# A change to a kernel

A Trainium2 kernel in Tile. Each change is traced through the code before it is run; then its result is given, and at the end why.

## The inputs

From the reference program:

~~~python
D_MODEL = 2048
BATCH = 1
SEQ = 512
DEPTH = 1
GRID_W = 64
MIX_WIDTH = D_MODEL
MLA_HEADS = 8
MLA_NOPE = 128
MLA_ROPE = 64
MLA_V = 128
MLA_Q_RANK = 512
MLA_KV_RANK = 256
ROPE_THETA = 10000.0
NA_HEADS = 8
NA_HEAD_DIM = 128
NA_ROWS_MAX = 8
NA_COLS = 16
D_FF = 4 * D_MODEL
Q_BLOCK = 128
NORM_EPS = 1e-6
MLA_WIDTH = MLA_HEADS * MLA_V
NA_WIDTH = NA_HEADS * NA_HEAD_DIM
MLA_QK = MLA_NOPE + MLA_ROPE
IN_COLS = MLA_Q_RANK + MLA_KV_RANK + MLA_ROPE + 3 * NA_WIDTH
kernel_name = "hybrid_mla_natten_sqrelu_block"
_drawn_inputs = setup_inputs
def setup_inputs(seed: int = 0) -> dict:
    key = jax.random.key(seed)
    ks = jax.random.split(key, 20)
    f32 = jnp.float32
    def nrm(k, shape, scale):
        return jax.random.normal(k, shape, f32) * scale
    def gain(k, n):
        return 1.0 + 0.02 * jax.random.normal(k, (DEPTH, n), f32)
    return {
        "x": jax.random.normal(ks[0], (BATCH, SEQ, D_MODEL), f32),
        "attn_norm_g": gain(ks[1], D_MODEL),
        "w_in": nrm(ks[2], (DEPTH, D_MODEL, IN_COLS), D_MODEL ** -0.5),
        "q_norm_g": gain(ks[3], MLA_Q_RANK),
        "w_uq": nrm(ks[4], (DEPTH, MLA_Q_RANK, MLA_HEADS * MLA_QK), MLA_Q_RANK ** -0.5),
        "kv_norm_g": gain(ks[5], MLA_KV_RANK),
        "w_ukv": nrm(ks[6], (DEPTH, MLA_KV_RANK, MLA_HEADS * (MLA_NOPE + MLA_V)), MLA_KV_RANK ** -0.5),
        "na_rpb": nrm(ks[7], (DEPTH, NA_HEADS, 2 * NA_ROWS_MAX - 1, 2 * NA_COLS - 1), 0.5),
        "mla_out_norm_g": gain(ks[8], MLA_WIDTH),
        "na_out_norm_g": gain(ks[9], NA_WIDTH),
        "w_out": nrm(ks[10], (DEPTH, MIX_WIDTH, D_MODEL), MIX_WIDTH ** -0.5),
        "mlp_norm_g": gain(ks[11], D_MODEL),
        "w_ff1": nrm(ks[12], (DEPTH, D_MODEL, D_FF), D_MODEL ** -0.5),
        "w_ff2": nrm(ks[13], (DEPTH, D_FF, D_MODEL), (1.5 * D_FF) ** -0.5),
        "final_norm_g": 1.0 + 0.02 * jax.random.normal(ks[14], (D_MODEL,), f32),
    }
def setup_inputs(seed=0):
    import zlib
    import numpy as np
    out = dict(_drawn_inputs(seed))
    spreads = {}
    factors = {'q_norm_g': 5.861,
     'kv_norm_g': 3.314,
     'mla_out_norm_g': 5.713,
     'na_out_norm_g': 5.424,
     'mlp_norm_g': 4.31,
     'final_norm_g': 2.8}
    for name, (base, spread) in spreads.items():
        noise = np.random.default_rng([zlib.crc32(name.encode()), seed]).standard_normal(out[name].shape)
        drawn = base * np.exp(spread * noise) if base else spread * noise
        out[name] = __import__('jax').numpy.asarray(drawn.astype(out[name].dtype))
    for name, factor in factors.items():
        out[name] = (out[name] * factor).astype(out[name].dtype)
    return out
~~~

## The kernel

This version passes the check below. Parts that the changes do not touch are left out, as marked.

~~~python
from contextlib import ExitStack
import numpy as np
import concourse.bass as bass
import concourse.tile as tile
from concourse import mybir
from concourse.masks import make_identity
from concourse._compat import with_exitstack
F32 = mybir.dt.float32
F32R = mybir.dt.float32r
AF = mybir.ActivationFunctionType
ALU = mybir.AluOpType
AX = mybir.AxisListType
PSUM = bass.MemoryType.PSUM
P = 128
D = 2048
S = 512
NM = S // P
DFF = 8192
QR, KVR, RP = 512, 256, 64
NCC = QR + KVR + RP
H = 8
QK = 192
EPS = 1e-6
MLA_SCALE = QK ** -0.5
NA_SCALE = 128 ** -0.5
UNIT = 1024
CH = [512] + [1024] * 7 + [512]
NSP = 3
G_MLP, G_Q, G_KV, G_A, G_N, G_IN, G_END = 0, 16, 20, 22, 30, 38, 54
@with_exitstack
def block_kernel(ctx, tc, x, xT, w_c, w_ckv, w_qkv, w_uqn, w_uqr, w_ukv, rpb, gcols, w_out, w_ff1, w_ff2, w_ff2s, g_fin,
                 cs, mask, out):
    nc = tc.nc
    KD = D // P
    stacks = {}
    def open_pool(name, bufs=1, **kw):
        e = ExitStack()
        p = e.enter_context(tc.tile_pool(name=name, bufs=bufs, **kw))
        stacks[name] = e
        return p
    def close_pool(name):
        stacks.pop(name).close()
    const = open_pool("const", side="left")
# ... lines 44 to 46 left out
    def mmt(name):
        return ps_mm.tile([P, 512], F32, name=name, tag="mm", bufs=4)
    def sct(name):
        return ps_ax.tile([P, 512], F32, name=name, tag="sc", bufs=2)
# ... lines 51 to 54 left out
    def raw_unit(src, name):
        n = src.shape[-1]
        raw = wp.tile([P, UNIT], F32, name=name + "r", tag="raw", bufs=3)
        nc.sync.dma_start(out=raw[:, :n], in_=src)
        return raw[:, :n]
    def unit_bufs(name):
        return [wp.tile([P, UNIT], F32R, name=f"{name}{t}", tag=t, bufs=4) for t in ("hi", "lo")]
    def unit(src, k, name):
        raw = raw_unit(src, name)
        n = src.shape[-1]
        u = [t[:, :n] for t in unit_bufs(name)]
        split(u[0], u[1], raw)
        return [t.rearrange("p (k n) -> p k n", k=k) for t in u]
    def split(hi, lo, src, scale=None):
        if scale is None:
            nc.scalar.copy(hi, src)
            nc.vector.tensor_tensor(out=lo, in0=src, in1=hi.bitcast(F32), op=ALU.subtract)
        else:
            nc.scalar.activation(hi, src, AF.Copy, scale=scale)
            nc.vector.scalar_tensor_tensor(out=lo, in0=src, scalar=scale, in1=hi.bitcast(F32),
                                           op0=ALU.mult, op1=ALU.subtract)
    def mm3(ps, a, b, first, last):
        (ah, al), (bh, bl) = a, b
        nc.tensor.matmul(ps, ah, bh, start=first, stop=False)
        nc.tensor.matmul(ps, ah, bl, start=False, stop=False)
        nc.tensor.matmul(ps, al, bh, start=False, stop=last)
    def scaled_copy(i, dst, src, scale):
        if i % 2 == 0:
# ... lines 83 to 88 stand in the diff
    nc.gpsimd.memset(nhalf, -0.5)
    ones = const.tile([P, P], F32, name="ones")
    nc.gpsimd.memset(ones, 1.0)
# ... lines 92 to 216 stand in the diff
    bvar = (0, 1, 1, 2)
# ... lines 218 to 264 stand in the diff
            nc.vector.tensor_scalar(out=pd, in0=pd, scalar1=st[:, 2:3], scalar2=None, op0=ALU.mult)
            tp = trt(f"nt{h}_{i}")
# ... lines 267 to 281 stand in the diff
        else:
            nc.scalar.activation(sq, po, AF.Square)
            nc.gpsimd.tensor_tensor(out=ss, in0=ss, in1=sq, op=ALU.add)
        nc.scalar.dma_start(out=dst[h * P:(h + 1) * P, :], in_=og)
    def token_rstd(ss, col, name):
        t = trt(name)
        for m in range(NM):
# ... lines 289 to 346 stand in the diff
        return uq, unit(w_ukv[0, p], 2, f"wk{p}")
    def mla_qk(h, uq, u):
        h2 = h % 2
        pq = mmt(f"mq{h}")
        for k in range(4):
            mm3(pq, pair(uq, k, slice(h2 * P, (h2 + 1) * P)), tuple(c[:, k] for c in cq), k == 0, k == 3)
        qq = [att.tile([P, S], F32R, name=f"mqs{h}_{j}", tag=f"mq{j}", bufs=2) for j in range(2)]
        split(qq[0], qq[1], pq)
        pk = mmt(f"mk{h}")
        for k in range(2):
            mm3(pk, pair(u, k, slice(h2 * 256, h2 * 256 + 128)), tuple(c[:, k] for c in ckv), k == 0, k == 1)
        kk = [att.tile([P, S], F32R, name=f"mks{h}_{j}", tag=f"mk{j}", bufs=2) for j in range(2)]
        split(kk[0], kk[1], pk)
        return qq, kk
    def mla_v(p, u):
        v = [att.tile([P, NM, 256], F32R, name=f"mv{p}_{j}", tag=f"mv{j}", bufs=2) for j in range(2)]
        for m in range(NM):
            pv_ = mmt(f"mvp{p}_{m}")
# ... lines 365 to 369 left out
    def mla_attn(p, h2, q, k, v):
        h = 2 * p + h2
        po = pvt(f"mo{h}")
        for half in range(2):
            pT = [att.tile([P, NM, 256], F32R, name=f"mpt{h}_{half}_{j}", tag=f"mpt{j}", bufs=2) for j in range(2)]
            for qh in range(2):
# ... lines 376 to 381 left out
                st = att.tile([P, 4], F32, name=f"mst{h}_{i}", tag="mst", bufs=6)
                nc.vector.reduce_max(out=st[:, 0:1], in_=sp, axis=AX.X)
                nc.vector.tensor_scalar(out=st[:, 1:2], in0=st[:, 0:1], scalar1=-MLA_SCALE, scalar2=None, op0=ALU.mult)
                pb = att.tile([P, S], F32, name=f"mp{h}_{i}", tag="mp", bufs=3)
# ... lines 386 to 393 left out
            for b in range(NM):
                mm3(po[:, half * 256:(half + 1) * 256], tuple(t[:, b, h2 * P:(h2 + 1) * P] for t in v),
                    tuple(t[:, b] for t in pT), b == 0, b == NM - 1)
        finish_head(att, po, h, G_A, ssa, a_d, "a")
    wts, vs, qks = {}, {}, {}
    def mla_proj(h):
        p = h // 2
        if h % 2 == 0:
            wts[p] = mla_weights(p)
        qks[h] = mla_qk(h, *wts[p])
        if h % 2 == 0:
            vs[p] = mla_v(p, wts[p][1])
    mla_proj(0)
# ... lines 407 to 415 stand in the diff
        return [iop.tile([P, UNIT], F32R, name=f"{name}_{j}", tag=f"io{j}", bufs=4) for j in range(2)]
    def load_T(src, i, name):
        t = [v.rearrange("p (k n) -> p k n", k=2) for v in iot(f"{name}{i}")]
        raw = wp.tile([P, UNIT], F32, name=f"{name}{i}r", tag="raw", bufs=3)
        rv = raw.rearrange("p (k n) -> p k n", k=2)
        nc.sync.dma_start(out=rv, in_=src.rearrange("(h p) n -> p h n", p=P)[:, 2 * i:2 * i + 2, :])
        split(t[0], t[1], rv)
        return t
    def out_half(aT, koff, n, evac, after=None, before=None):
        ps = [mmt(f"wo{koff}_{n}_{m}") for m in range(NM)]
# ... lines 426 to 438 left out
    X = []
# ... lines 440 to 443 left out
    def swap_pools():
# ... lines 445 to 448 left out
        X.extend([xpool.tile([P, 512], F32, name=f"X{n}_{m}") for m in range(NM)] for n in range(4))
# ... lines 450 to 453 left out
        def ev(m, ps, n=n):
# ... lines 455 to 457 left out
    ops1 = open_pool("ops1", side="right")
    hrp = open_pool("hrp", side="right")
    hr = hrp.tile([P, 8, S], F32, name="hr")
    hs_ = [hrp.tile([P, S], F32, name=f"hs{m}") for m in range(NM)]
    x_d = [tc.dram_tile([S, 512], F32, name=f"x_d{n}") for n in range(4)]
    ssx = const.tile([P, NM, 4], F32, name="ssx")
    ST = 48
    A = {k: [None, None] for k in ("a11", "a12", "a22", "s1", "s2", "s3", "s4")}
    def opt(pool, nm, g):
        if pool is iop:
            A[nm][g] = [v.rearrange("p (k n) -> p k n", k=4) for v in iot(f"{nm}_{g}")]
# ... lines 469 to 476 stand in the diff
        lo_, hi_ = hr[:, 4 * g:4 * g + 4, :256], hr[:, 4 * g:4 * g + 4, 256:]
        if n < 2:
            for j in range(4):
                nc.scalar.activation(hr[:, 4 * g + j], t[j], AF.Copy, scale=gks[j])
            o = opt(pools, "a11", g)
            split(o[0], o[1], lo_)
            TT(lo_, lo_, hi_, ALU.subtract)
            o = opt(pools, "s3", g)
            split(o[0], o[1], lo_)
            return None
        o = opt(pools, "a12", g)
# ... lines 488 to 504 left out
        def rest(pool):
            o = opt(pool, "a22", g)
            for j in range(4):
                split(o[0][:, j], o[1][:, j], t[j][:, 256:], gks[j])
        return rest
    for n in range(4):
        def ev(m, ps, n=n):
# ... lines 512 to 534 left out
        if n == 3:
            close_pool("xpool")
            rk = open_pool("rk", side="left")
        rest = mix(n, t, *((ops1, ops1) if n < 3 else (iop, rk)))
        if n == 2:
            rest(ops1)
        for m in range(NM):
            jk = hs[m]
# ... lines 543 to 545 left out
    rest(vp)
    R2 = 32
    es = stat[:, ST + 8:ST + 8 + NM]
    nc.vector.reciprocal(out=es, in_=stat[:, ST:ST + NM])
    nc.vector.tensor_scalar(out=es, in0=es, scalar1=EPS, scalar2=None, op0=ALU.mult)
    nc.vector.reduce_sum(out=stat[:, R2:R2 + NM], in_=ssx, axis=AX.X)
    nc.vector.scalar_tensor_tensor(out=stat[:, R2:R2 + NM], in0=stat[:, R2:R2 + NM], scalar=1.0 / D, in1=es, op0=ALU.mult, op1=ALU.add)
    nc.vector.reciprocal(out=stat[:, R2:R2 + NM], in_=stat[:, R2:R2 + NM])
    NC_ = len(CH)
    home = [(c, q) for c in range(NC_) for q in range(CH[c] // 256)]
    f_d = [[tc.dram_tile([P, UNIT], F32, name=f"f_d{c}_{q}") for q in range(CH[c] // 256)] for c in range(NC_)]
# ... lines 557 to 570 stand in the diff
        if i == 0:
            return first[kh]
# ... lines 573 to 613 stand in the diff
            nc.scalar.activation(v[h], v[h], AF.Square)
        c, q = home[i]
        nc.scalar.dma_start(out=f_d[c][q], in_=vt)
        if strassen(c):
            a11, a21, a12, a22 = (vt[:, j * 256:(j + 1) * 256] for j in range(4))
            st = sb(vp, "sv", i, UNIT, 2)
            s1, s2, s3, s4 = (st[:, j * 256:(j + 1) * 256] for j in range(4))
            TT(s1, a21, a22, ALU.add)
            TT(s3, a11, a21, ALU.subtract)
            TT(s2, s1, a11, ALU.subtract)
# ... lines 624 to 630 stand in the diff
    fpool = open_pool("fpool", side="left")
    fsp = open_pool("fsp", side="left")
    sfp = open_pool("sfp", side="right")
    SF = [sfp.tile([P, 8, 2, 256], F32, name=f"SF{th}") for th in range(2)]
    def sf(m, n):
        return SF[m // 2][:, 2 * n:2 * n + 2, m % 2, :]
    F, SS = {}, {}
    def load_f(c, q):
        if q == 0:
# ... lines 640 to 645 left out
        if c == 0:
            raw = raw_unit(f_d[c][q], name)
        else:
            raw = fsp.tile([P, UNIT], F32, name=name + "r", tag="fr", bufs=2)
# ... lines 650 to 652 left out
    def load_s(c, q):
        if q == 0:
            SS[c] = []
        raw = fsp.tile([P, UNIT], F32, name=f"sr{c}_{q}", tag="fr", bufs=2)
# ... lines 657 to 672 left out
        ps = [f2t(f"f2_{c}_{n}_{m}") for m in range(NM)]
# ... lines 674 to 686 left out
    BLK = {"a11": 0, "a21": 1, "a12": 2, "a22": 3, "s1": 0, "s2": 1, "s3": 2, "s4": 3}
    def sprod(ps, c, a, b, first):
        kw = dict(skip_group_check=True)
        src = (F if a[0] == "a" else SS)[c]
        for mm in range(2):
# ... lines 692 to 701 left out
        nm = f"{c}_{j}"
# ... lines 703 to 714 left out
        b11, b21, b12, b22 = ld(0, 0), ld(1, 0), ld(0, 1), ld(1, 1)
        PX, PY, PZ = (half(f2t(f"s{x}{nm}")) for x in "xyz")
        t2 = fsp.tile([P, UNIT], F32, name=f"st2_{nm}", tag="st2", bufs=1)
# ... lines 718 to 743 left out
    for c in range(NC_ - 1):
        nf = [(load_f, c + 1, q) for q in range(CH[c + 1] // 256)]
        ns_ = [(load_s, c + 1, q) for q in range(4)] if strassen(c + 1) else []
        def pop(lst):
            if lst:
                f, *a = lst.pop(0)
                f(*a)
        todo = nf + ns_
        if strassen(c):
# ... lines 753 to 760 stand in the diff
        while todo:
            pop(todo)
        k0 += CH[c]
    close_pool("fsp")
    lpool = open_pool("lpool", side="left")
    gF = lpool.tile([P, D], F32, name="gF")
    nc.scalar.dma_start(out=gF, in_=g_fin.partition_broadcast(P))
    us = {}
    for n in range(4):
        for g in range(2):
            src = w_ff2[k0 // 256 + g, n]
            if n == 1:
                raw = raw_unit(src, f"wl{n}_{g}")
# ... lines 774 to 780 left out
            raw = raw_unit(src, f"wl{n}_{g}")
# ... lines 782 to 784 left out
    RF = 36
# ... lines 786 to 797 left out
        jk = lpool.tile([P, S], F32, name=f"fj{m}", tag="fj", bufs=1)
# ... lines 799 to 811 left out
        nc.vector.reduce_sum(out=r, in_=ssx[:, m], axis=AX.X)
# ... lines 813 to 823 left out
def _constants():
# ... lines 825 to 831 left out
    mask = np.zeros((P, 3, 256), np.float32)
    ql = np.arange(P)[:, None] // 8
    j = np.arange(256)[None, :] // 8
    for v, (col, kcol) in enumerate(((ql, j - 8), (16 + ql, 8 + j), (48 + ql, 40 + j))):
        st = np.clip(col - 8, 0, 48)
# ... lines 837 to 839 left out
def kernel(**inputs):
# ... lines 841 to 846 left out
    rp = np.zeros((H, 47, 15), np.float32)
    rp[:, 8:39, :] = rpb.transpose(0, 2, 1)
    cs, mask = _constants()
    xp = a["x"].reshape(8, 64, D).transpose(1, 0, 2).reshape(S, D)
    gcols = np.concatenate([cols(a[n][0]) for n in ("mlp_norm_g", "q_norm_g", "kv_norm_g", "mla_out_norm_g", "na_out_norm_g", "attn_norm_g")], axis=1)
    def pack(w, k, n):
        kk, nn = w.shape
        return w.reshape(kk // (k * P), k, P, nn // n, n).transpose(0, 3, 2, 1, 4).reshape(kk // (k * P), nn // n, P, k * n)
    w2, r0 = [], 0
    for ch in CH:
        w2.append(a["w_ff2"][0][r0:r0 + ch].reshape(ch // 256, 2, P, D).transpose(1, 0, 2, 3).reshape(ch, D))
# ... lines 858 to 866 stand in the diff
        "w_ff2": pack(w2, 2, 512), "w_ff2s": pack(w2[512:DFF - 512, :NSP * 512], 4, 256), "g_fin": a["final_norm_g"], "cs": cs, "mask": mask,
    }
    nc = bacc.Bacc("TRN2", target_bir_lowering=False, num_devices=1)
    arrays, args = {}, []
    for name, v in feeds.items():
        v = np.ascontiguousarray(v)
        arrays[f"in_{name}_dram"] = v
        args.append(nc.dram_tensor(f"in_{name}_dram", v.shape, mybir.dt.from_np(v.dtype), kind="ExternalInput").ap())
    args.append(nc.dram_tensor("out_0_dram", (S, D), F32, kind="ExternalOutput").ap())
# ... lines 876 to 880 left out
~~~

## The check

Each version is built for the chip and then run in the instruction-level simulator with its race detector on. The run must end, and the outputs must be finite and agree with the reference within bounds. A version can fail by a data race, a semaphore race, a deadlock, NaN or inf, wrong values, a read of memory that it has not written, or a refusal by the build. The simulator fills memory that was never written with NaN and refuses most reads of bytes that still belong to an earlier tile. Tile gives a tile its slot at its first write; tiles of one tag take their slots in the order in which the code first writes them, while other ready work may be reordered; a deadlock over slots is found when the kernel is built. The race detector takes semaphore waits and drains, with what follows from them, as order. Queue order serves between TensorE's matmuls and transposes, except in the row-tile case below; on another engine it does not order a compute instruction's write after an earlier compute instruction's read, whatever the distance. It also counts as data races, when nothing orders them, two engines on one PSUM bank and 32-partition quadrant, reads included; two matmuls from different row tiles of one tiling mode into one bank and quadrant; and two Pool instructions in which different Q7 cores both read or both write the same 16 partitions, the cores being counted from each operand's start partition. A wait on an engine's compute instruction covers its earlier compute instructions. Most reads of SBUF or PSUM bytes last written under another tensor's name are refused, padding included.

## Change 1, to the kernel above

~~~diff
--- before.py
+++ after.py
@@ -83,6 +83,8 @@
             nc.scalar.activation(dst, src, AF.Copy, scale=scale)
         else:
             nc.vector.tensor_scalar(out=dst, in0=src, scalar1=scale, scalar2=None, op0=ALU.mult)
+    def pair(u, k, cs_):
+        return tuple(t[:, k, cs_] for t in u)
     ident = const.tile([P, P], F32, name="ident")
     make_identity(nc, ident)
     nhalf = const.tile([P, 4], F32, name="nhalf")
@@ -92,125 +94,224 @@
     gc = const.tile([P, G_END], F32, name="gc")
     nc.scalar.dma_start(out=gc, in_=gcols)
     css = const.tile([P, 2, NM, RP // 2], F32, name="css")
-    stat = const.tile([P, 64], F32, name="stat")
+    stat = const.tile([P, 96], F32, name="stat")
     def rstd(dst, ss, n, cnt):
         nc.vector.tensor_scalar(out=dst, in0=ss, scalar1=1.0 / n, scalar2=EPS, op0=ALU.mult, op1=ALU.add)
         nc.gpsimd.tensor_tensor(out=dst, in0=dst, in1=nhalf[:, :cnt], op=ALU.pow)
     HR = RP // 2
-    qsp = open_pool("qsp", side="right")
-    cqp = open_pool("cqp", side="left")
-    cq = [cqp.tile([P, 4, S], F32R, name=f"cq{j}") for j in range(2)]
-    qst = [qsp.tile([P, S], F32R, name=f"qst{h}") for h in range(H)]
-    ckn = cqp.tile([P, NM, KVR + RP], F32, name="ckn")
-    krd = cqp.tile([P, NM, 2, RP], F32, name="krd")
-    rB = cqp.tile([P, S], F32, name="rB")
+    KH = KD // 2
+    SQ_, RQ_, SX, RX, SP, SS_ = 8, 12, 40, 4, 64, 68
     hpool = open_pool("hpool", side="right")
-    hT = [[hpool.tile([P, 2, S], F32R, name=f"hT{g}_{j}") for j in range(2)] for g in range(KD // 2)]
-    def hTk(k, ms):
-        return tuple(t[:, k % 2, ms] for t in hT[k // 2])
-    def pair(u, k, cs_):
-        return tuple(t[:, k, cs_] for t in u)
-    xT_v = xT.rearrange("(k p) t -> p k t", p=P)
-    SX, RX, SQ_, RQ_ = 40, 4, 8, 12
-    ln = open_pool("ln", side="right")
+    AT = [[hpool.tile([P, 3, 256], F32R, name=f"AT{k}_{j}") for j in range(2)] for k in range(KH)]
+    AS = [[hpool.tile([P, 4, 256], F32R, name=f"AS{k}_{j}") for j in range(2)] for k in range(KH)]
+    lat = open_pool("lat", side="left")
+    cn = lat.tile([P, NM, QR], F32, name="cn")
+    ckn = lat.tile([P, NM, KVR + RP], F32, name="ckn")
+    krd = lat.tile([P, NM, 2, RP], F32, name="krd")
+    jk = lat.tile([P, QR], F32, name="jk")
+    ln = open_pool("ln", side="left")
+    def square_sum(i, dst, src, junk):
+        nc.scalar.activation(junk, src, AF.Square, accum_out=dst)
+    def spread(name, col, ps):
+        for m in range(NM):
+            dg = ln.tile([P, P], F32, name=f"{name}{m}", tag="dg", bufs=2)
+            nc.vector.tensor_scalar(out=dg, in0=ident, scalar1=stat[:, col + m:col + m + 1], scalar2=None, op0=ALU.mult)
+            nc.tensor.matmul(ps[:, m * P:(m + 1) * P], ones, dg, start=True, stop=True)
+    xv = x.rearrange("(m p) n -> p m n", p=P)
+    xc = ln.tile([P, NM, 256], F32, name="xc", tag="xn", bufs=1)
+    nc.sync.dma_start(out=xc, in_=xv[:, :, :256])
+    rB = ln.tile([P, 4, 256], F32, name="rB")
+    for m in range(NM):
+        square_sum(m, stat[:, SP + m:SP + m + 1], xc[:, m], xc[:, m])
+    rstd(stat[:, SS_:SS_ + NM], stat[:, SP:SP + NM], 256, NM)
+    rt_ = mmt("rbt")
+    spread("dg", SS_, rt_)
+    rt2 = rt_.rearrange("p (h n) -> p h n", h=2)
+    nc.vector.tensor_copy(out=rB[:, 1:3], in_=rt2[:, 0:1].broadcast_to([P, 2, 256]))
+    nc.vector.tensor_copy(out=rB[:, 0:4:3], in_=rt2[:, 1:2].broadcast_to([P, 2, 256]))
     pcs = [mmt(f"pc{m}") for m in range(NM)]
-    for g in range(KD // 2):
-        xt = ln.tile([P, 2, S], F32, name=f"xt{g}", tag="xt", bufs=3)
-        nc.sync.dma_start(out=xt, in_=xT_v[:, 2 * g:2 * g + 2])
-        u = unit(w_c[g, 0], 2, f"wc{g}")
+    pks = [(sct, sct, trt, pvt)[m](f"pk{m}")[:, :KVR + RP] for m in range(NM)]
+    def TT(out, a, b, op):
+        nc.vector.tensor_tensor(out=out, in0=a, in1=b, op=op)
+    def sums(k, xt):
+        a21, a11, a12, a22 = (xt[:, b] for b in range(4))
+        TT(a22, a21, a22, ALU.add)
+        TT(a21, a11, a21, ALU.subtract)
+        TT(a11, a22, a11, ALU.subtract)
+        TT(a12, a12, a11, ALU.subtract)
+        split(AS[k][0], AS[k][1], xt)
+    pend = None
+    for k in range(KH):
+        xt = ln.tile([P, 4, 256], F32, name=f"xt{k}", tag="xt", bufs=4)
+        nc.sync.dma_start(out=xt, in_=xT[k].rearrange("p (b n) -> p b n", b=4))
+        u = unit(w_c[k, 0], 2, f"wc{k}")
+        u2 = unit(w_ckv[k, 0], 2, f"wk{k}")
         for j in range(2):
-            k = 2 * g + j
-            split(hT[g][0][:, j], hT[g][1][:, j], xt[:, j], gc[:, G_IN + k:G_IN + k + 1])
+            nc.vector.scalar_tensor_tensor(out=xt[:, 2 * j:2 * j + 2], in0=xt[:, 2 * j:2 * j + 2],
+                                           scalar=gc[:, G_IN + k + KH * j:G_IN + k + KH * j + 1],
+                                           in1=rB[:, 2 * j:2 * j + 2], op0=ALU.mult, op1=ALU.mult)
+        a21 = [ln.tile([P, 256], F32R, name=f"a21_{k}_{j}", tag=f"a21{j}", bufs=2) for j in range(2)]
+        split(AT[k][0], AT[k][1], xt[:, 1:4])
+        split(a21[0], a21[1], xt[:, 0])
+        if pend is not None:
+            sums(*pend)
+        pend = (k, xt)
+        xn = ln.tile([P, 1024], F32, name=f"xn{k}", tag="xn", bufs=1)
+        nc.sync.dma_start(out=xn, in_=x[(k // 2) * P:(k // 2 + 1) * P, (k % 2) * 1024:(k % 2 + 1) * 1024])
+        square_sum(k, stat[:, SX + k:SX + k + 1], xn, xn)
         for j in range(2):
-            k = 2 * g + j
             for m in range(NM):
-                mm3(pcs[m], hTk(k, slice(m * P, (m + 1) * P)), pair(u, j, slice(0, QR)), k == 0, k == KD - 1)
+                ms = slice(m % 2 * P, (m % 2 + 1) * P)
+                if j == 0 and m > 1:
+                    a = tuple(t[:, ms] for t in a21)
+                else:
+                    a = tuple(t[:, (m // 2 + 1 if j else 0), ms] for t in AT[k])
+                st, sp_ = k == 0 and j == 0, k == KH - 1 and j == 1
+                mm3(pcs[m], a, pair(u, j, slice(0, QR)), st, sp_)
+                mm3(pks[m], a, pair(u2, j, slice(0, KVR + RP)), st, sp_)
+    sums(*pend)
     nc.scalar.dma_start(out=css, in_=cs)
+    nc.vector.reduce_sum(out=stat[:, RX:RX + NM], in_=stat[:, SX:SX + 2 * NM].rearrange("p (m j) -> p m j", j=2), axis=AX.X)
+    r_ = stat[:, RX:RX + NM]
+    nc.vector.tensor_scalar(out=r_, in0=r_, scalar1=1.0 / D, scalar2=EPS, op0=ALU.mult, op1=ALU.add)
+    TT(r_, r_, stat[:, SS_:SS_ + NM], ALU.mult)
+    TT(r_, r_, stat[:, SS_:SS_ + NM], ALU.mult)
+    nc.gpsimd.tensor_tensor(out=r_, in0=r_, in1=nhalf[:, :NM], op=ALU.pow)
     for m in range(NM):
-        for j in range(2):
-            xn = ln.tile([P, 1024], F32, name=f"xn{m}_{j}", tag="xn", bufs=2)
-            nc.sync.dma_start(out=xn, in_=x[m * P:(m + 1) * P, j * 1024:(j + 1) * 1024])
-            nc.scalar.activation(xn, xn, AF.Square, accum_out=stat[:, SX + 2 * m + j:SX + 2 * m + j + 1])
-    nc.vector.reduce_sum(out=stat[:, RX:RX + NM], in_=stat[:, SX:SX + 2 * NM].rearrange("p (m j) -> p m j", j=2), axis=AX.X)
-    rstd(stat[:, RX:RX + NM], stat[:, RX:RX + NM], D, NM)
-    cns = []
+        scaled_copy(m, cn[:, m], pcs[m], stat[:, RX + m:RX + m + 1])
     for m in range(NM):
-        cn = ln.tile([P, QR], F32, name=f"cn{m}")
-        scaled_copy(m, cn, pcs[m], stat[:, RX + m:RX + m + 1])
-        cns.append(cn)
-    for m, cn in enumerate(cns):
-        jk = ln.tile([P, QR], F32, name=f"jq{m}", tag="jq", bufs=1)
-        nc.scalar.activation(jk, cn, AF.Square, accum_out=stat[:, SQ_ + m:SQ_ + m + 1])
-    rstd(stat[:, RQ_:RQ_ + NM], stat[:, SQ_:SQ_ + NM], QR, NM)
-    for m, cn in enumerate(cns):
-        nc.vector.tensor_scalar(out=cn, in0=cn, scalar1=stat[:, RQ_ + m:RQ_ + m + 1], scalar2=None, op0=ALU.mult)
-    for k in range(4):
-        t = (trt, sct, pvt, sct)[k](f"ct{k}")
-        for m, cn in enumerate(cns):
-            nc.tensor.transpose(t[:, m * P:(m + 1) * P], cn[:, k * P:(k + 1) * P], ident)
-        split(cq[0][:, k], cq[1][:, k], t, gc[:, G_Q + k:G_Q + k + 1])
-    rt_ = sct("rbt")
-    for m in range(NM):
-        dg = ln.tile([P, P], F32, name=f"dg{m}", tag="dg", bufs=2)
-        nc.vector.tensor_scalar(out=dg, in0=ident, scalar1=stat[:, RX + m:RX + m + 1], scalar2=None, op0=ALU.mult)
-        nc.tensor.matmul(rt_[:, m * P:(m + 1) * P], ones, dg, start=True, stop=True)
-    nc.vector.tensor_copy(out=rB, in_=rt_)
-    urs = []
-    for g in range(2):
-        raw = raw_unit(w_uqr[g, 0], f"wr{g}")
-        hi, lo = unit_bufs(f"wr{g}")
-        split(hi, lo, raw)
-        urs.append((hi, lo))
-    pr = []
-    for m in range(NM):
-        pt = sct(f"pr{m}")
-        for k in range(4):
-            mm3(pt, tuple(c[:, k, m * P:(m + 1) * P] for c in cq),
-                tuple(t[:, (k % 2) * 512:(k % 2 + 1) * 512] for t in urs[k // 2]), k == 0, k == 3)
-        pr.append(pt)
-    qrn = ln.tile([P, NM, H, 2, 2, HR], F32, name="qrn")
-    for m in range(NM):
-        pv_ = pr[m].rearrange("p (h d r) -> p h d r", h=H, d=2)
-        cb = css[:, 0, m].unsqueeze(1).broadcast_to([P, H, HR])
-        sb = css[:, 1, m].unsqueeze(1).broadcast_to([P, H, HR])
-        tt = [ln.tile([P, H, HR], F32, name=f"rt{m}_{j}", tag=f"rt{j}", bufs=1) for j in range(4)]
-        for j, (d, f) in enumerate(((0, cb), (1, sb), (0, sb), (1, cb))):
-            nc.vector.tensor_tensor(out=tt[j], in0=pv_[:, :, d], in1=f, op=ALU.mult)
-        nc.vector.tensor_tensor(out=qrn[:, m, :, 0, 0], in0=tt[0], in1=tt[1], op=ALU.subtract)
-        nc.vector.tensor_tensor(out=qrn[:, m, :, 0, 1], in0=tt[2], in1=tt[3], op=ALU.add)
-        nc.scalar.copy(qrn[:, m, :, 1], qrn[:, m, :, 0])
-    for h in range(H):
-        t = (pvt, trt)[h % 2](f"qt{h}")
-        for m in range(NM):
-            nc.tensor.transpose(t[:, m * P:(m + 1) * P],
-                                qrn[:, m, h].rearrange("p e d r -> p (e d r)"), ident)
-        nc.scalar.copy(qst[h], t)
-        lo = qst[h][RP:]
-        nc.vector.tensor_tensor(out=lo, in0=t[RP:], in1=lo.bitcast(F32), op=ALU.subtract)
+        scaled_copy(m + 1, ckn[:, m], pks[m], stat[:, RX + m:RX + m + 1])
+    rt_ = mmt("rhot")
+    spread("dh", RX, rt_)
     close_pool("ln")
     n_d = tc.dram_tile([P * H, S], F32, name="n_d")
     a_d = tc.dram_tile([P * H, S], F32, name="a_d")
     g_d = tc.dram_tile([8, H, 47, 8], F32, name="g_d")
     b_d = tc.dram_tile([P, H, 256], F32, name="b_d")
+    cq_d = tc.dram_tile([P, NM, QR], F32, name="cq_d")
+    ckv_d = tc.dram_tile([P, NM, KVR], F32, name="ckv_d")
+    kr_d = tc.dram_tile([P, NM, 2 * RP], F32, name="kr_d")
+    q_d, k_d, v_d = ([tc.dram_tile([P, 1024], F32, name=f"{t}_d{p}") for p in range(4)] for t in "qkv")
     for qr in range(8):
         nc.gpsimd.dma_start(out=g_d[qr], in_=rpb[:, :, 7 - qr:15 - qr])
     for ql in range(16):
         nc.gpsimd.dma_start(out=b_d[ql * 8:(ql + 1) * 8],
                             in_=g_d[:, :, 15 - ql:47 - ql, :].rearrange("q h c r -> q h (c r)"))
-    na = open_pool("na", side="right")
-    msk = na.tile([P, 3, 256], F32, name="msk")
-    nc.scalar.dma_start(out=msk, in_=mask)
+    def opB(nm, src):
+        u = unit_bufs(nm)
+        split(u[0], u[1], src)
+        return [t.rearrange("p (k n) -> p k n", k=8) for t in u]
+    def strassen_t(nm, getA, b, m1, tile, v, t2, mid=None):
+        def prod(ps, a, bop, first):
+            for kk in range(8):
+                ah, al = getA(a, kk)
+                bh, bl = (t[:, kk] for t in bop)
+                kw = dict(skip_group_check=True)
+                nc.tensor.matmul(ps, bh, ah, start=first and kk == 0, stop=False, **kw)
+                nc.tensor.matmul(ps, bh, al, start=False, stop=False, **kw)
+                nc.tensor.matmul(ps, bl, ah, start=False, stop=kk == 7, **kw)
+        b11, b21, b12, b22 = b
+        PX, PY, PZ = mmt(f"px{nm}")[:, :256], mmt(f"py{nm}")[:, :256], mmt(f"pz{nm}")[:, :256]
+        prod(PX, "a11", opB(f"ob11{nm}", b11), True)
+        u2, z5 = tile("u2", 256), tile("z5", 256)
+        nc.scalar.copy(m1, PX)
+        prod(PY, "a12", opB(f"ob21{nm}", b21), True)
+        if mid is not None:
+            mid()
+        TT(b11, b12, b11, ALU.subtract)
+        TT(t2, b22, b11, ALU.subtract)
+        prod(PX, "s2", opB(f"ot2{nm}", t2), False)
+        TT(v[0][:, :256], PY, m1, ALU.add)
+        nc.scalar.copy(u2, PX)
+        prod(PZ, "s1", opB(f"ot1{nm}", b11), True)
+        nc.scalar.copy(z5, PZ)
+        TT(b12, b22, b12, ALU.subtract)
+        prod(PX, "s3", opB(f"ot3{nm}", b12), False)
+        TT(v[1][:, 256:], PX, z5, ALU.add)
+        prod(PZ, "s4", opB(f"ob22{nm}", b22), False)
+        TT(v[1][:, :256], PZ, u2, ALU.add)
+        TT(t2, b21, t2, ALU.subtract)
+        prod(PX, "a22", opB(f"ot4{nm}", t2), False)
+        return PX
+    nap = open_pool("nap", side="right")
+    rho = nap.tile([P, S], F32, name="rho")
+    nc.vector.tensor_copy(out=rho, in_=rt_)
+    HA = {"a11": (0, AT), "a12": (1, AT), "a22": (2, AT), "s3": (0, AS), "s2": (1, AS), "s4": (2, AS), "s1": (3, AS)}
+    def getH(a, kk):
+        b, t = HA[a]
+        return tuple(w[:, b] for w in t[kk])
+    def latents():
+        for m in range(NM):
+            nc.scalar.activation(jk, cn[:, m], AF.Square, accum_out=stat[:, SQ_ + m:SQ_ + m + 1])
+        rstd(stat[:, RQ_:RQ_ + NM], stat[:, SQ_:SQ_ + NM], QR, NM)
+        for m in range(NM):
+            nc.scalar.activation(cn[:, m], cn[:, m], AF.Copy, scale=stat[:, RQ_ + m:RQ_ + m + 1])
+        for m in range(NM):
+            nc.scalar.activation(jk[:, :KVR], ckn[:, m, :KVR], AF.Square, accum_out=stat[:, 16 + m:17 + m])
+        rstd(stat[:, 20:24], stat[:, 16:20], KVR, NM)
+        for m in range(NM):
+            c = ckn[:, m, :KVR]
+            nc.scalar.activation(c, c, AF.Copy, scale=stat[:, 20 + m:21 + m])
+        kt_ = jk.rearrange("p (j m r) -> p j m r", j=4, m=NM)
+        x1, x2 = ckn[:, :, KVR:KVR + HR], ckn[:, :, KVR + HR:]
+        for j, (a, f) in enumerate(((x1, css[:, 0]), (x2, css[:, 1]), (x1, css[:, 1]), (x2, css[:, 0]))):
+            nc.vector.tensor_tensor(out=kt_[:, j], in0=a, in1=f, op=ALU.mult)
+        nc.vector.tensor_tensor(out=krd[:, :, 0, :HR], in0=kt_[:, 0], in1=kt_[:, 1], op=ALU.subtract)
+        nc.vector.tensor_tensor(out=krd[:, :, 0, HR:], in0=kt_[:, 2], in1=kt_[:, 3], op=ALU.add)
+        nc.scalar.copy(krd[:, :, 1], krd[:, :, 0])
+        nc.sync.dma_start(out=cq_d, in_=cn)
+        nc.sync.dma_start(out=ckv_d, in_=ckn[:, :, :KVR])
+        nc.sync.dma_start(out=kr_d, in_=krd.rearrange("p m d r -> p m (d r)"))
+    def na_proj(which, p, mid):
+        i = which * 4 + p
+        nm = f"_{which}{p}"
+        b = []
+        for nh in range(2):
+            for kh in range(2):
+                src = w_qkv[kh, 2 * i + nh]
+                if nh == 0:
+                    b.append(raw_unit(src, f"nb{kh}{nm}"))
+                else:
+                    t = nap.tile([P, UNIT], F32, name=f"nb{kh}1{nm}", tag="b1", bufs=2)
+                    nc.sync.dma_start(out=t, in_=src)
+                    b.append(t)
+        def tile(t, w):
+            return nap.tile([P, w], F32, name=f"n{t}{nm}", tag=t, bufs=1)
+        vt = nap.tile([P, 1024], F32, name=f"nv{nm}", tag="v", bufs=2)
+        v = [vt[:, h * 512:(h + 1) * 512] for h in range(2)]
+        PX = strassen_t(nm, getH, b, tile("m1", 256), tile, v, tile("t2", UNIT), mid)
+        if which < 2:
+            nc.scalar.copy(v[0][:, 256:], PX)
+            vv = vt.rearrange("p (h n) -> p h n", h=2)
+            TT(vv, vv, rho.unsqueeze(1).broadcast_to([P, 2, S]), ALU.mult)
+            nc.scalar.dma_start(out=(q_d, k_d)[which][p], in_=vt)
+            return None
+        nc.scalar.copy(v[0][:, 256:], PX)
+        def rest():
+            vn = nap.tile([P, NM, 256], F32, name=f"vn{p}", tag="v", bufs=2)
+            for g in range(2):
+                t = sct(f"vt{p}_{g}").rearrange("p (m h d) -> p m h d", m=2, h=2)
+                for mm in range(2):
+                    m = 2 * g + mm
+                    for h in range(2):
+                        nc.tensor.transpose(t[:, mm, h], v[h][:, m * P:(m + 1) * P], ident)
+                for mm in range(2):
+                    m = 2 * g + mm
+                    nc.scalar.activation(vn[:, m].rearrange("p (h d) -> p h d", h=2), t[:, mm], AF.Copy,
+                                         scale=stat[:, RX + m:RX + m + 1])
+            nc.scalar.dma_start(out=v_d[p], in_=vn.rearrange("p m d -> p (m d)"))
+        return rest
+    vT = [na_proj(2, 0, None)]
+    latents()
+    close_pool("lat")
+    na = open_pool("na", side="left")
     ssn = na.tile([P, S], F32, name="ssn")
-    pbs = []
-    for b in range(2):
-        widths = (256, 384, 384, 256)
-        pb = [na.tile([P, w], F32, name=f"pb{b}_{i}") for i, w in enumerate(widths)]
-        nc.gpsimd.memset(pb[0][:, 192:], 0.0)
-        nc.gpsimd.memset(pb[3][:, :64], 0.0)
-        for i in (1, 2):
-            nc.gpsimd.memset(pb[i][:, :64], 0.0)
-            nc.gpsimd.memset(pb[i][:, 320:], 0.0)
-        pbs.append(pb)
+    pbs = [na.tile([P, w], F32, name=f"pb{i}") for i, w in enumerate((256, 384, 384, 256))]
+    nc.gpsimd.memset(pbs[0][:, 192:], 0.0)
+    nc.gpsimd.memset(pbs[3][:, :64], 0.0)
+    for i in (1, 2):
+        nc.gpsimd.memset(pbs[i][:, :64], 0.0)
+        nc.gpsimd.memset(pbs[i][:, 320:], 0.0)
     doff = (0, 64, 64, 64)
     k0s = (0, 64, 192, 320)
     nks = (192, 256, 256, 192)
@@ -218,47 +319,28 @@
     boff = (64, 0, 0, 0)
     blk0 = (0, 0, 1, 2)
     nblk = (2, 3, 3, 2)
-    def na_proj(p):
-        vn = na.tile([P, NM, 256], F32, name=f"vn{p}", tag="vn", bufs=2)
-        qs, ks_ = [], []
-        for which, lst in ((0, qs), (1, ks_)):
-            pq = [mmt(f"nq{p}_{which}_{h}") for h in range(2)]
-            for g in range(4):
-                u = unit(w_qkv[g, which * 4 + p], 4, f"wq{p}_{which}_{g}")
-                for j in range(4):
-                    k = 4 * g + j
-                    for h in range(2):
-                        mm3(pq[h], pair(u, j, slice(h * P, (h + 1) * P)), hTk(k, slice(0, S)), k == 0, k == KD - 1)
-            for h in range(2):
-                t = na.tile([P, S], F32, name=f"qk{p}_{which}_{h}", tag=f"qk{which}", bufs=4)
-                nc.vector.tensor_tensor(out=t, in0=pq[h], in1=rB, op=ALU.mult)
-                lst.append(t)
-        pvs = [mmt(f"nv{p}_{m}") for m in range(NM)]
-        for g in range(4):
-            u = unit(w_qkv[g, 8 + p], 4, f"wv{p}_{g}")
-            for j in range(4):
-                k = 4 * g + j
-                for m in range(NM):
-                    mm3(pvs[m][:, :256], hTk(k, slice(m * P, (m + 1) * P)), pair(u, j, slice(0, 256)), k == 0, k == KD - 1)
-        for m in range(NM):
-            nc.scalar.activation(vn[:, m, :], pvs[m][:, :256], AF.Copy, scale=stat[:, RX + m:RX + m + 1])
-        return vn, qs, ks_
-    def na_attn(p, h2, vn, qT, kT):
-        h = 2 * p + h2
-        bt = na.tile([P, 256], F32, name=f"bt{h}", tag="bt", bufs=2)
+    def na_attn(h):
+        p, h2 = h // 2, h % 2
+        qT, kT = (na.tile([P, S], F32, name=f"n{t}{h}", tag=f"n{t}", bufs=1) for t in "qk")
+        vn = na.tile([P, NM, P], F32, name=f"nvn{h}", tag="nv", bufs=1)
+        nc.sync.dma_start(out=qT, in_=q_d[p][:, h2 * S:(h2 + 1) * S])
+        nc.sync.dma_start(out=kT, in_=k_d[p][:, h2 * S:(h2 + 1) * S])
+        nc.sync.dma_start(out=vn, in_=v_d[p].rearrange("p (m d) -> p m d", m=NM)[:, :, h2 * P:(h2 + 1) * P])
+        bt = na.tile([P, 256], F32, name=f"bt{h}", tag="bt", bufs=1)
         nc.sync.dma_start(out=bt, in_=b_d[:, h, :])
         bm = na.tile([P, 3, 256], F32, name=f"bm{h}", tag="bm", bufs=1)
-        nc.gpsimd.tensor_tensor(out=bm, in0=msk, in1=bt.unsqueeze(1).broadcast_to([P, 3, 256]), op=ALU.add)
+        nc.sync.dma_start(out=bm, in_=mask)
+        nc.gpsimd.tensor_tensor(out=bm, in0=bm, in1=bt.unsqueeze(1).broadcast_to([P, 3, 256]), op=ALU.add)
         po = pvt(f"no{h}")
         for i in range(4):
             nk, k0 = nks[i], k0s[i]
             sp = sct(f"ns{h}_{i}")
             nc.tensor.matmul(sp[:, :nk], qT[:, i * P:(i + 1) * P], kT[:, k0:k0 + nk], start=True, stop=True)
-            pb = pbs[h % 2][i]
+            pb = pbs[i]
             pd = pb[:, doff[i]:doff[i] + nk]
             nc.vector.scalar_tensor_tensor(out=pd, in0=sp[:, :nk], scalar=NA_SCALE,
                                            in1=bm[:, bvar[i], boff[i]:boff[i] + nk], op0=ALU.mult, op1=ALU.add)
-            st = na.tile([P, 3], F32, name=f"nst{h}_{i}", tag="nst", bufs=6)
+            st = na.tile([P, 3], F32, name=f"nst{h}_{i}", tag="nst", bufs=4)
             nc.vector.tensor_reduce(out=st[:, 0:1], in_=pd, axis=AX.X, op=ALU.max, negate=True)
             nc.scalar.activation(pd, pd, AF.Exp, bias=st[:, 0:1], scale=1.0, accum_out=st[:, 1:2])
             nc.vector.reciprocal(out=st[:, 2:3], in_=st[:, 1:2])
@@ -267,15 +349,15 @@
             nb = nblk[i]
             for b in range(nb):
                 nc.tensor.transpose(tp[:, b * P:(b + 1) * P], pb[:, b * P:(b + 1) * P], ident)
-            pT = na.tile([P, 384], F32, name=f"npt{h}_{i}", tag="npt", bufs=3)
+            pT = na.tile([P, 384], F32, name=f"npt{h}_{i}", tag="npt", bufs=2)
             nc.scalar.copy(pT[:, :nb * P], tp[:, :nb * P])
             for b in range(nb):
-                nc.tensor.matmul(po[:, i * P:(i + 1) * P], vn[:, blk0[i] + b, h2 * P:(h2 + 1) * P],
+                nc.tensor.matmul(po[:, i * P:(i + 1) * P], vn[:, blk0[i] + b],
                                  pT[:, b * P:(b + 1) * P], start=(b == 0), stop=(b == nb - 1))
-        finish_head(na, po, h, G_N, ssn, n_d, "n")
-    def finish_head(pool, po, h, goff, ss, dst, tag):
+        finish_head(na, po, h, G_N, ssn, n_d, "n", 1)
+    def finish_head(pool, po, h, goff, ss, dst, tag, bufs=2):
         sq = pool.tile([P, S], F32, name=f"{tag}sq{h}", tag="fsq", bufs=1)
-        og = pool.tile([P, S], F32, name=f"{tag}og{h}", tag="fog", bufs=2)
+        og = pool.tile([P, S], F32, name=f"{tag}og{h}", tag="fog", bufs=bufs)
         nc.scalar.activation(og, po, AF.Copy, scale=gc[:, goff + h:goff + h + 1])
         if h == 0:
             nc.scalar.activation(ss, po, AF.Square)
@@ -289,58 +371,85 @@
             nc.tensor.matmul(t[:, m:m + 1], ss[:, m * P:(m + 1) * P], ones[:, :1], start=True, stop=True)
         nc.vector.tensor_scalar(out=stat[:, col:col + NM], in0=t[:, :NM], scalar1=1.0 / (H * P), scalar2=EPS, op0=ALU.mult, op1=ALU.add)
         nc.gpsimd.tensor_tensor(out=stat[:, col:col + NM], in0=stat[:, col:col + NM], in1=nhalf[:, :NM], op=ALU.pow)
-    prev = None
+    RN, RA, R2, RF = 24, 28, 32, 36
+    mid = vT[0]
     for p in range(4):
-        cur = na_proj(p)
-        if prev is not None:
+        for which in (2, 0, 1):
+            if (p, which) != (0, 2):
+                mid = na_proj(which, p, mid)
+        if p > 0:
             for h2 in range(2):
-                na_attn(p - 1, h2, prev[0], prev[1][h2], prev[2][h2])
-        prev = cur
-    for h2 in range(2):
-        na_attn(3, h2, prev[0], prev[1][h2], prev[2][h2])
-    RN, RA, R2, RF = 24, 28, 32, 36
-    token_rstd(ssn, RN, "rn")
-    close_pool("na")
-    pcs = [mmt(f"pk{m}") for m in range(NM)]
-    for g in range(KD // 2):
-        u = unit(w_ckv[g, 0], 2, f"wck{g}")
-        for j in range(2):
-            k = 2 * g + j
-            for m in range(NM):
-                mm3(pcs[m][:, :KVR + RP], hTk(k, slice(m * P, (m + 1) * P)), pair(u, j, slice(0, KVR + RP)),
-                    k == 0, k == KD - 1)
+                na_attn(2 * p - 2 + h2)
+    close_pool("nap")
     close_pool("hpool")
-    att = open_pool("att", side="right")
-    prj = open_pool("prj", side="right")
-    ckv = [prj.tile([P, 2, S], F32R, name=f"ckv{j}") for j in range(2)]
-    krh = att.tile([P, S], F32R, name="krh")
-    krl = att.tile([RP, S], F32R, name="krl")
+    qsp = open_pool("qsp", side="right")
+    qst = [qsp.tile([P, S], F32R, name=f"qst{h}") for h in range(H)]
+    krh = qsp.tile([P, S], F32R, name="krh")
+    krl = qsp.tile([RP, S], F32R, name="krl")
+    cq = [qsp.tile([P, 4, S], F32R, name=f"cq{j}") for j in range(2)]
+    ckv = [qsp.tile([P, 2, S], F32R, name=f"ckv{j}") for j in range(2)]
+    ln = open_pool("ln", side="right")
+    cn = ln.tile([P, NM, QR], F32, name="cnl")
+    ckn = ln.tile([P, NM, KVR], F32, name="cknl")
+    krs = ln.tile([P, NM, 2 * RP], F32, name="krs")
+    nc.sync.dma_start(out=cn, in_=cq_d)
+    nc.sync.dma_start(out=ckn, in_=ckv_d)
+    nc.sync.dma_start(out=krs, in_=kr_d)
+    for k in range(4):
+        t = (trt, pvt)[k % 2](f"ct{k}")
+        for m in range(NM):
+            nc.tensor.transpose(t[:, m * P:(m + 1) * P], cn[:, m, k * P:(k + 1) * P], ident)
+        split(cq[0][:, k], cq[1][:, k], t, gc[:, G_Q + k:G_Q + k + 1])
+    urs = []
+    for g in range(2):
+        raw = raw_unit(w_uqr[g, 0], f"wr{g}")
+        hi, lo = unit_bufs(f"wr{g}")
+        split(hi, lo, raw)
+        urs.append((hi, lo))
+    pr = []
     for m in range(NM):
-        scaled_copy(m, ckn[:, m], pcs[m][:, :KVR + RP], stat[:, RX + m:RX + m + 1])
-    for m in range(NM):
-        jk = prj.tile([P, KVR], F32, name=f"jkv{m}", tag="jkv", bufs=1)
-        nc.scalar.activation(jk, ckn[:, m, :KVR], AF.Square, accum_out=stat[:, 16 + m:17 + m])
-    rstd(stat[:, 20:24], stat[:, 16:20], KVR, NM)
-    for m in range(NM):
-        c = ckn[:, m, :KVR]
-        nc.vector.tensor_scalar(out=c, in0=c, scalar1=stat[:, 20 + m:21 + m], scalar2=None, op0=ALU.mult)
-    kt_ = prj.tile([P, 4, NM, HR], F32, name="kt_")
-    x1, x2 = ckn[:, :, KVR:KVR + HR], ckn[:, :, KVR + HR:]
-    for j, (a, f) in enumerate(((x1, css[:, 0]), (x2, css[:, 1]), (x1, css[:, 1]), (x2, css[:, 0]))):
-        nc.vector.tensor_tensor(out=kt_[:, j], in0=a, in1=f, op=ALU.mult)
-    nc.vector.tensor_tensor(out=krd[:, :, 0, :HR], in0=kt_[:, 0], in1=kt_[:, 1], op=ALU.subtract)
-    nc.vector.tensor_tensor(out=krd[:, :, 0, HR:], in0=kt_[:, 2], in1=kt_[:, 3], op=ALU.add)
-    nc.scalar.copy(krd[:, :, 1], krd[:, :, 0])
+        pt = (mmt, sct)[m % 2](f"pr{m}")
+        for k in range(4):
+            mm3(pt, tuple(c[:, k, m * P:(m + 1) * P] for c in cq),
+                tuple(t[:, (k % 2) * 512:(k % 2 + 1) * 512] for t in urs[k // 2]), k == 0, k == 3)
+        pr.append(pt)
     for k in range(2):
-        t = sct(f"kt{k}")
+        t = (trt, pvt)[k](f"kt{k}")
         for m in range(NM):
             nc.tensor.transpose(t[:, m * P:(m + 1) * P], ckn[:, m, k * P:(k + 1) * P], ident)
         split(ckv[0][:, k], ckv[1][:, k], t, gc[:, G_KV + k:G_KV + k + 1])
     t = trt("krt")
     for m in range(NM):
-        nc.tensor.transpose(t[:, m * P:(m + 1) * P], krd[:, m].rearrange("p d r -> p (d r)"), ident)
+        nc.tensor.transpose(t[:, m * P:(m + 1) * P], krs[:, m], ident)
     nc.scalar.copy(krh, t)
     nc.vector.tensor_tensor(out=krl, in0=t[:RP], in1=krh[:RP].bitcast(F32), op=ALU.subtract)
+    qrn = ln.tile([P, NM, H, 2, 2, HR], F32, name="qrn")
+    for m in range(NM):
+        pv_ = pr[m].rearrange("p (h d r) -> p h d r", h=H, d=2)
+        cb = css[:, 0, m].unsqueeze(1).broadcast_to([P, H, HR])
+        sb_ = css[:, 1, m].unsqueeze(1).broadcast_to([P, H, HR])
+        tt = [ln.tile([P, H, HR], F32, name=f"rt{m}_{j}", tag=f"rt{j}", bufs=1) for j in range(4)]
+        for j, (d, f) in enumerate(((0, cb), (1, sb_), (0, sb_), (1, cb))):
+            nc.vector.tensor_tensor(out=tt[j], in0=pv_[:, :, d], in1=f, op=ALU.mult)
+        nc.vector.tensor_tensor(out=qrn[:, m, :, 0, 0], in0=tt[0], in1=tt[1], op=ALU.subtract)
+        nc.vector.tensor_tensor(out=qrn[:, m, :, 0, 1], in0=tt[2], in1=tt[3], op=ALU.add)
+        nc.scalar.copy(qrn[:, m, :, 1], qrn[:, m, :, 0])
+    def rope_T():
+        for h in range(H):
+            t = (pvt, trt)[h % 2](f"qt{h}")
+            for m in range(NM):
+                nc.tensor.transpose(t[:, m * P:(m + 1) * P],
+                                    qrn[:, m, h].rearrange("p e d r -> p (e d r)"), ident)
+            nc.scalar.copy(qst[h], t)
+            lo = qst[h][RP:]
+            nc.vector.tensor_tensor(out=lo, in0=t[RP:], in1=lo.bitcast(F32), op=ALU.subtract)
+    na_attn(6)
+    rope_T()
+    close_pool("ln")
+    na_attn(7)
+    token_rstd(ssn, RN, "rn")
+    close_pool("na")
+    att = open_pool("att", side="right")
     ssa = att.tile([P, S], F32, name="ssa")
     def mla_weights(p):
         uq = unit(w_uqn[0, p], 4, f"wq{p}")
@@ -407,9 +516,6 @@
     for h in range(H):
         if h + 1 < H:
             mla_proj(h + 1)
-        else:
-            close_pool("prj")
-            close_pool("cqp")
         mla_attn(h // 2, h % 2, *qks[h], vs[h // 2])
     iop = open_pool("iop", side="left")
     def iot(name):
@@ -469,8 +575,6 @@
         else:
             A[nm][g] = [pool.tile([P, 4, 256], F32R, name=f"{nm}_{g}_{j}") for j in range(2)]
         return A[nm][g]
-    def TT(out, a, b, op):
-        nc.vector.tensor_tensor(out=out, in0=a, in1=b, op=op)
     def mix(n, t, pools, pool4):
         g = n % 2
         gks = [gc[:, G_MLP + 4 * n + j:G_MLP + 4 * n + j + 1] for j in range(4)]
@@ -557,14 +661,6 @@
     s_d = [[tc.dram_tile([P, UNIT], F32, name=f"s_d{c}_{q}") for q in range(CH[c] // 256)] for c in range(NC_)]
     def strassen(c):
         return 0 < c < NC_ - 1
-    def prod(ps, a, b, first):
-        for kk in range(8):
-            ah, al = (t[:, kk % 4] for t in A[a][kk // 4])
-            bh, bl = (t[:, kk] for t in b)
-            kw = dict(skip_group_check=True)
-            nc.tensor.matmul(ps, bh, ah, start=first and kk == 0, stop=False, **kw)
-            nc.tensor.matmul(ps, bh, al, start=False, stop=False, **kw)
-            nc.tensor.matmul(ps, bl, ah, start=False, stop=kk == 7, **kw)
     def blk(i, kh, nh):
         if nh == 0:
             return raw_unit(w_ff1[kh, 2 * i], f"b{kh}0_{i}")
@@ -573,41 +669,16 @@
         b = rk.tile([P, UNIT], F32, name=f"b{kh}1_{i}", tag=f"b{kh}1", bufs=2)
         nc.sync.dma_start(out=b, in_=w_ff1[kh, 2 * i + 1])
         return b
-    def opB(nm, src):
-        u = unit_bufs(nm)
-        split(u[0], u[1], src)
-        return [t.rearrange("p (k n) -> p k n", k=8) for t in u]
     def sb(pool, nm, i, w, bufs):
         return pool.tile([P, w], F32, name=f"{nm}_{i}", tag=nm, bufs=bufs)
-    def pair_a(i):
-        b11 = blk(i, 0, 0)
-        PX = mmt(f"px{i}")[:, :256]
-        prod(PX, "a11", opB(f"ob11_{i}", b11), True)
-        m1 = sb(rk, "m1", i, 256, 1)
-        return b11, PX, m1
-    def pair_b(i, b11, PX, m1):
-        b21, b12, b22 = blk(i, 1, 0), blk(i, 0, 1), blk(i, 1, 1)
-        PY, PZ = mmt(f"py{i}")[:, :256], sct(f"pz{i}")[:, :256]
-        u2, z5 = sb(rk, "u2", i, 256, 1), sb(rk, "z5", i, 256, 1)
+    def getA(a, kk):
+        return tuple(t[:, kk % 4] for t in A[a][kk // 4])
+    def ff1_pair(i):
+        b = [blk(i, kh, nh) for nh in range(2) for kh in range(2)]
         vt = sb(vp, "v", i, UNIT, 2)
         v = [vt[:, h * 512:(h + 1) * 512] for h in range(2)]
         t2 = sb(rk, "t2", i, UNIT, 1) if i else wp.tile([P, UNIT], F32, name="t2_0", tag="raw", bufs=3)
-        nc.scalar.copy(m1, PX)
-        prod(PY, "a12", opB(f"ob21_{i}", b21), True)
-        TT(b11, b12, b11, ALU.subtract)
-        TT(t2, b22, b11, ALU.subtract)
-        prod(PX, "s2", opB(f"ot2_{i}", t2), False)
-        TT(v[0][:, :256], PY, m1, ALU.add)
-        nc.scalar.copy(u2, PX)
-        prod(PZ, "s1", opB(f"ot1_{i}", b11), True)
-        nc.scalar.copy(z5, PZ)
-        TT(b12, b22, b12, ALU.subtract)
-        prod(PX, "s3", opB(f"ot3_{i}", b12), False)
-        TT(v[1][:, 256:], PX, z5, ALU.add)
-        prod(PZ, "s4", opB(f"ob22_{i}", b22), False)
-        TT(v[1][:, :256], PZ, u2, ALU.add)
-        TT(t2, b21, t2, ALU.subtract)
-        prod(PX, "a22", opB(f"ot4_{i}", t2), False)
+        PX = strassen_t(f"_{i}", getA, b, sb(rk, "m1", i, 256, 1), lambda t, w: sb(rk, t, i, w, 1), v, t2)
         nc.scalar.activation(v[0][:, 256:], PX, AF.Relu)
         for h in (1, 0):
             nc.scalar.activation(v[h], v[h], AF.Relu)
@@ -624,7 +695,7 @@
             TT(s4, a12, s2, ALU.subtract)
             nc.sync.dma_start(out=s_d[c][q], in_=st)
     for i in range(DFF // 256):
-        pair_b(i, *pair_a(i))
+        ff1_pair(i)
     close_pool("rk")
     close_pool("vp")
     close_pool("ops1")
@@ -753,8 +824,7 @@
             for j in range(NSP):
                 spair(c, j, no_hook)
         def late():
-            pop(todo)
-            if strassen(c):
+            for _ in range(2):
                 pop(todo)
         for n in range(NSP if strassen(c) else 0, 4):
             plain(c, n, k0, late)
@@ -858,9 +928,12 @@
         r0 += ch
     w2 = np.concatenate(w2)
     w_in, w_uq = a["w_in"][0], a["w_uq"][0].reshape(QR, H, QK)
+    kperm = np.arange(D).reshape(2, D // 256, P).transpose(1, 0, 2).reshape(-1)
+    xh = xp.T.reshape(2, D // 256, P, S)
+    xh = np.concatenate([xh[0][:, :, S // 2:], xh[0][:, :, :S // 2], xh[1]], axis=2)
     feeds = {
-        "x": xp, "xT": xp.T,
-        "w_c": pack(w_in[:, :QR], 2, QR), "w_ckv": pack(w_in[:, QR:NCC], 2, KVR + RP), "w_qkv": pack(w_in[:, NCC:], 4, 256),
+        "x": xp, "xT": xh,
+        "w_c": pack(w_in[kperm, :QR], 2, QR), "w_ckv": pack(w_in[kperm, QR:NCC], 2, KVR + RP), "w_qkv": pack(w_in[:, NCC:], 8, P),
         "w_uqn": pack(w_uq[:, :, :P].reshape(QR, H * P), 4, 256), "w_uqr": pack(w_uq[:, :, P:].reshape(QR, H * RP), 2, 512),
         "w_ukv": pack(a["w_ukv"][0], 2, 512),
         "rpb": rp, "gcols": gcols, "w_out": pack(a["w_out"][0], 2, 512), "w_ff1": pack(a["w_ff1"][0], 8, P),
~~~

### Trace

1. Hunks in order.
   - `pair` moves up.
   - The front end is rewritten: `stat` 64→96 columns; pools `hpool` (AT, AS), `lat` and `ln`; `xt` from the new `xh` layout; PSUM `pcs` in tag mm, `pks` in sc, sc, tr, pv.
   - New DRAM tiles cq_d, ckv_d, kr_d, q_d, k_d, v_d; `opB` and `strassen_t` become shared; new `na_proj` in `nap`.
   - `na_attn` reloads q, k, v from DRAM; one `pbs` set; bufs cut.
   - Latents are reloaded into `qsp`/`ln`; heads 6 and 7 surround `rope_T`.
   - `prj` and `cqp` closes go; `TT` and `prod` move; `ff1_pair` uses `strassen_t`; `late` pops two; the feeds change.

2. `stat` columns: RX 4-7, SQ_ 8-11, RQ_ 12-15, KV 16-23, RN 24, RA 28, R2 32, RF 36, SX 40-47, ST 48-55, `es` 56-59, SP 64-67, SS_ 68-71. None overlap, and 72 ≤ 96.

3. Layout of `xt`. `xh` joins K-half 0 second tokens, K-half 0 first tokens, then K-half 1, giving (8, 128, 1024). So blocks 0..3 are a21, a11, a12, a22, as `sums` names them. `AT` takes `xt[:, 1:4]`, so its indices 0, 1, 2 are a11, a12, a22, as in `HA`. The scalar `G_IN + k + KH*j` hits K half j for blocks 2j, 2j+1. `rB[:, 1:3]` holds first tokens and `rB[:, 0:4:3]` (0 and 3) second tokens, which fits the blocks.

4. `sums`: block 3 becomes a21+a22 = s1, block 0 a11-a21 = s3, block 1 s1-a11 = s2, block 2 a12-s2 = s4. `HA` says s3:0, s2:1, s4:2, s1:3. Does it overwrite xt before `split(AT…)` and `split(a21…)` read it? Those are traced earlier, in the iteration that sets `pend`, and Tile records the write after read. `xt` has bufs=4 with two tiles live at a time, so no slot cycle.

5. Latent matmuls, k=0, middle, 7. For j=0, m=0,1 use AT index 0 and m=2,3 use a21. For j=1, m=0,1 use index 1 and m=2,3 index 2, columns `m % 2`. `kperm` orders rows (k, half, p), so `pack(…, 2, …)` gives half j at `t[:, j]`, which `pair(u, j, …)` takes. Start is only at k=0, j=0 and stop at k=7, j=1. The eight accumulators are separate tiles, hence separate banks; "rbt" frees its mm slot once the two rB copies have read it, so pc3 can start.

6. Does the partial norm cancel? The operands carry SS. `r_` is (mean+EPS)·SS², raised to -0.5, which is true rstd/SS. SX+k maps to m=k//2, j=k%2, and `xn` reads exactly that block. Multiplying by RX restores the normalisation; `rho` and the V scale use the same RX.

7. Strassen. b is filled nh-major: kh0/nh0, kh1/nh0, kh0/nh1, kh1/nh1, which is `b11, b21, b12, b22`. `pack(w_in[:, NCC:], 8, P)` has shape (2, 24, 128, 1024); index 2i+nh is head 2p+nh. Products: PX=P1, copied to m1; PY=P2; PX+=s2·t2 gives U2; PZ=s1·t1=P5; PX+=s3·t3 gives U3; v1 second = U3+P5; PZ+=s4·b22, plus u2 gives v1 first; PX+=a22(b21-t2) gives c21. These are the right four quadrants. PX and PZ restart with `start=False` in banks that only they clear. The Trainium skill's PSUM page allows a synchronised mid-group read, and Tile orders ACT/DVE against TensorE per bank.

8. Slots in `nap`. Tag v, bufs=2: the V-tile, then `vn` in `mid()` (before the q tile's first write), then q's tile after the transposes release the V-tile, then k's after `vn`'s DMA. No cycle. `mid` runs once for each V: the (0,2) trip is skipped because `vT` did it. b1 holds two per projection; raw takes two of three. mm takes PX, PY, PZ plus at first "rhot", released by the `rho` copy.

9. Space, bytes. Printed const: 512+32+512+224+1024+384+64 = 2752. wp: 12288+32768 = 45056. hpool: 16×(3072+4096) = 114688. Front: lat 8192+5120+2048+2048 = 17408; ln 4096+4096+16384+4096+1024 = 29696. Sum 209600, under 208 KiB = 212992. Next, nap: 2048+8192+3072+4096+8192 = 25600; with lat 205504. Then na: 2048+5120+6144+1024+3072+128+3072+2048+2048 = 24704; sum 162496+25600+24704 = 212800. That is 192 bytes under. Lines 44 to 46, where wp and the PSUM pools must open, are left out, so an unseen const tile could tip this; nothing printed does.

10. Pool order: right stack hpool, nap, both closed in reverse, then qsp, ln. Left: lat, ln, ln closed, lat closed, then na. `att` opens on qsp as before, so the stack is unchanged for `swap_pools` (left out). With att, iop, qsp and wp the total is roughly 182 KiB.

11. `latents` reads `cn` and `ckn` written by `scaled_copy`, and `css` from DMA. `kt_` splits jk 512 = 4×4×32. The DRAM stores precede close of lat, and cnl, cknl, krs are loaded whole. q_d[p] is (h, token), sliced `h2*S`; v_d is (m, h·d), sliced per head. `vt` and `vn` are fully written before their DMA: all four quadrants, all m.

12. `na_attn`: heads 0..5 run at p=1..3, then 6 and 7; each p's stores precede. One `pbs` set: padding is memset once, only `pd` is rewritten, and Tile orders that after the transposes. `bm` is DMA-filled, then added in place on Pool, lane-aligned, no PSUM. bt and bm at bufs=1 only serialise.

13. Reload section: pr0, pr2 in mm, pr1, pr3 in sc; all are read into `qrn` before `na_attn(6)` asks for sc. `po` of head 6 is done before `rope_T` uses pv. krl and `qst[h][RP:]` have one PSUM and one SBUF input with matching partitions.

14. `ff1_pair`, i=0: raw order b11, b21, t2_0, three slots; i=1's raws follow released ones. PZ moves to mm, where four slots serve three. Names such as "px_10" and "wk0r" recur; default names from a loop variable recur by design, so that is no sign of refusal.

15. `late`: at c=0, 8 calls of two pops each over n=0..3 against 4 + 4 tasks. It only moves the F[1] and SS[1] loads earlier; strassen chunks already popped two. The F and SS tile lines are left out.

16. No fault found. The riskiest new access is the in-place chain on `xt` feeding AT/AS, closed by `if pend is not None: sums(*pend)` after the splits. The tightest resource is SBUF in step 9, with 192 bytes spare on printed lines. The forecast is a pass, with a build refusal for space as the main alternative.

Verdict before the run: it passes the check (chance of passing: 77 in 100).

### Result

The version passed the check.

## Why change 1 passed

A near version was refused by the build:

~~~text
ValueError: Not enough space for pool "ln" with 33 kb per partition, max_allocated=0 in MemoryType.SB. There was 32.15625 kb per partition left
  Pool allocated at kernel.py:38
  line 950, in kernel: block_kernel(tc, *args)
  line 893, in block_kernel: close_pool(name)
  line 42, in close_pool: stacks.pop(name).close()
~~~

From that version to this one (the hunks that bear on the fault; one other is left out):

~~~diff
--- before.py
+++ after.py
@@ -119,5 +119,5 @@
             nc.tensor.matmul(ps[:, m * P:(m + 1) * P], ones, dg, start=True, stop=True)
     xv = x.rearrange("(m p) n -> p m n", p=P)
-    xc = ln.tile([P, NM, 256], F32, name="xc", tag="xn", bufs=2)
+    xc = ln.tile([P, NM, 256], F32, name="xc", tag="xn", bufs=1)
     nc.sync.dma_start(out=xc, in_=xv[:, :, :256])
     rB = ln.tile([P, 4, 256], F32, name="rB")
@@ -157,5 +157,5 @@
             sums(*pend)
         pend = (k, xt)
-        xn = ln.tile([P, 1024], F32, name=f"xn{k}", tag="xn", bufs=2)
+        xn = ln.tile([P, 1024], F32, name=f"xn{k}", tag="xn", bufs=1)
         nc.sync.dma_start(out=xn, in_=x[(k // 2) * P:(k // 2 + 1) * P, (k % 2) * 1024:(k % 2 + 1) * 1024])
         square_sum(k, stat[:, SX + k:SX + k + 1], xn, xn)
~~~

SBUF space is where this change could most easily have broken, because `hpool`, `lat`, `ln`, `wp` and `const` coexist.

- `ln` holds `xt` at 16384 bytes, `rB` at 4096, the `a21` tags at 4096, `dg` at 1024 and the shared tag `xn`.
- With `tag="xn", bufs=1`, `xc` and every `xn{k}` share one 4096-byte slot, so the pool is 29696 bytes, or 29 KiB.
- The near version's `bufs=2` makes it 33792 bytes, exactly the "33 kb" in the message. Only 32.15625 kb (32928 bytes) was left, so it was 864 bytes too large. With one slot, 3232 bytes remain.

The rule, that a pool must fit in what the open pools leave, comes from the message. That a tag costs `bufs` times its largest tile comes from the way Tile pools work.

One slot is safe. `xc` is finished once its four `square_sum` calls have run, and each `xn{k}` is loaded, then squared in place, before the next load. Tile orders each reuse of the slot.

The arithmetic also holds by the code: `sums(*pend)` follows the splits that need the original `xt`, and `RX` cancels the partial scale in `SS_`.

On a chip. No chip run of this version is shown, and a pass in the simulator leaves that open.

The trace in hindsight. The forecast was right. Step 9 decided it. Its recounted sums hold: 29696 for `ln`, 209600 for the front end, 212800 with `nap` and `na` open. 

The message sharpens step 9. Its 32928 bytes left is 160 less than the 33088 implied by the printed tiles against 212992, so unprinted tiles, padding or a usable total a little under 208 KiB probably account for 160; the message does not say which. Carried to the `nap` plus `na` stage, the 192 spare bytes would be about 32, which is likely and not run.

Steps 10 and 15 leaned partly on left-out lines, and step 14's view of recurring names was a guess. The pass settles that those names are accepted and that every pool fits.

To carry over. When a rewrite keeps large operand pools resident beside a staging pool, add up each coexisting set of pools in bytes, counting every tag as `bufs` times its largest tile. One extra 4096-byte slot was enough for the build to refuse `ln` here.
